# A change to a kernel

A Trainium2 kernel in Tile. Each change is traced through the code before it is run; then its result is given, and at the end why.

## The inputs

From the reference program:

~~~python
D_MODEL = 1024
BATCH = 1
SEQ = 1024
DEPTH = 1
DEC_BATCH = 8
DEC_SEQ = 4
PAST_LEN = 256
PAGE_SIZE = 128
HG_HEADS = 4
HG_DK = 128
HG_DV = 128
HG_WIDTH = HG_HEADS * HG_DV
HG_CHUNK = 64
AT_HEADS = 4
AT_DH = 128
AT_WIDTH = AT_HEADS * AT_DH
IDX_HEADS = 8
IDX_DIM = 64
IDX_SCALE = (IDX_HEADS * IDX_DIM) ** -0.5
TOPK_MAX = 256
Q_BLOCK = 128
D_FF = 4 * D_MODEL
EPS = 1e-6
_WIDTHS = (HG_HEADS * HG_DK, HG_HEADS * HG_DK, HG_WIDTH, HG_WIDTH,
           AT_WIDTH, AT_WIDTH, AT_WIDTH,
           IDX_HEADS * IDX_DIM, IDX_DIM, IDX_HEADS,
           D_MODEL, D_MODEL)
D_IN = sum(_WIDTHS)
kernel_name = "hgrn2_dsa_gated_hybrid_step"
_drawn_inputs = setup_inputs
def setup_inputs(seed: int = 0) -> dict:
    key = jax.random.key(seed)
    ks = jax.random.split(key, 24)
    n_pages = PAST_LEN // PAGE_SIZE
    n_used = DEC_BATCH * n_pages
    n_phys = n_used + n_used // 4
    nrm = lambda k, shape, s: jax.random.normal(k, shape, jnp.float32) * s
    page_table = jax.random.permutation(ks[0], n_phys)[:n_used].reshape(DEC_BATCH, n_pages).astype(jnp.int32)
    return {
        "x_prompt": nrm(ks[1], (BATCH, SEQ, D_MODEL), 1.0),
        "x_sample": nrm(ks[2], (DEC_BATCH, DEC_SEQ, D_MODEL), 1.0),
        "cache_k": nrm(ks[3], (DEPTH, n_phys, PAGE_SIZE, AT_HEADS, AT_DH), 1.0),
        "cache_v": nrm(ks[4], (DEPTH, n_phys, PAGE_SIZE, AT_HEADS, AT_DH), 1.0),
        "cache_idx_k": nrm(ks[5], (DEPTH, n_phys, PAGE_SIZE, IDX_DIM), 1.0),
        "state_hgrn": nrm(ks[6], (DEPTH, DEC_BATCH, HG_HEADS, HG_DK, HG_DV), 0.3),
        "page_table": page_table,
        "lb_logits": nrm(ks[7], (DEPTH + 1, HG_HEADS * HG_DK), 0.5),
        "w_in": nrm(ks[8], (DEPTH, D_MODEL, D_IN), D_MODEL ** -0.5),
        "hg_norm": 1.0 + nrm(ks[9], (DEPTH, HG_DV), 0.01),
        "w_a": nrm(ks[10], (DEPTH, HG_WIDTH, D_MODEL), HG_WIDTH ** -0.5),
        "w_b": nrm(ks[11], (DEPTH, AT_WIDTH, D_MODEL), AT_WIDTH ** -0.5),
        "w_o": nrm(ks[12], (DEPTH, D_MODEL, D_MODEL), D_MODEL ** -0.5),
        "norm1": 1.0 + nrm(ks[13], (DEPTH, D_MODEL), 0.01),
        "norm2": 1.0 + nrm(ks[14], (DEPTH, D_MODEL), 0.01),
        "w_up": nrm(ks[15], (DEPTH, D_MODEL, D_FF), D_MODEL ** -0.5),
        "w_down": nrm(ks[16], (DEPTH, D_FF, D_MODEL), D_FF ** -0.5),
        "norm_f": 1.0 + nrm(ks[17], (D_MODEL,), 0.01),
    }
def setup_inputs(seed=0):
    import zlib
    import numpy as np
    out = dict(_drawn_inputs(seed))
    spreads = {}
    factors = {'hg_norm': 8.0, 'norm1': 4.258, 'norm2': 6.559, 'norm_f': 5.688}
    for name, (base, spread) in spreads.items():
        noise = np.random.default_rng([zlib.crc32(name.encode()), seed]).standard_normal(out[name].shape)
        drawn = base * np.exp(spread * noise) if base else spread * noise
        out[name] = __import__('jax').numpy.asarray(drawn.astype(out[name].dtype))
    for name, factor in factors.items():
        out[name] = (out[name] * factor).astype(out[name].dtype)
    return out
~~~

## The kernel

This version passes the check below. Parts that the changes do not touch are left out, as marked.

~~~python
import collections
import itertools
from contextlib import ExitStack
import concourse.bass as bass
import concourse.tile as tile
from concourse import mybir
from concourse.masks import make_identity
from concourse._compat import with_exitstack
F32 = mybir.dt.float32
F32R = mybir.dt.float32r
BF16 = mybir.dt.bfloat16
I32 = mybir.dt.int32
AF = mybir.ActivationFunctionType
ALU = mybir.AluOpType
AX = mybir.AxisListType
PSUM = bass.MemoryType.PSUM
D = 1024
NP = 1024
NS = 32
T = NP + NS
CH = 352
NCH = 3
NTB = 9
EPS = 1e-6
NEG = -1.0e30
LOW = -3.0e38
IDX_SCALE = 512 ** -0.5
AT_SCALE = 128 ** -0.5
TOPK = 256
TOPK_S = 65
TOPK_GROUPS = (((7, 2), True), ((6,), True), ((5, 4, 3), False))
LEVELS = (64, 32, 16, 8, 4, 2, 1)
N_UNITS = 26
DOTS_S, DOTS_L = "sstts", "sstsstss"
CUTS = (0, 352, 704, 1056)
GROUPS, FIRST_W = ((0,), (1,), (2,), (3, 4), (5, 6), (7, 8)), 2
TH, TC = 528, 264
ORDER = ("P1", "P2", "P6", "P5", "P7", "P4", "P3")
NU, NPAIR = 16, 14
CUT = ((0, 2, 6, 10, 14), (0, 3, 7, 11, 14), (0, 4, 8, 12, 14), (0, 4, 8, 12, 14))
JOBS = [("up", i, 0, 4) for i in range(NU)] + [("down", m, CUT[m][r], CUT[m][r + 1]) for r in range(4) for m in range(4)]
NJ = len(JOBS)
TAKE = {p: (NU - 1, NU - 1, NU, NU + 1)[p] if p < 4 else max(j for j in range(NU, NJ) if JOBS[j][2] <= p - 4 < JOBS[j][3])
        for p in range(NPAIR)}
SEVEN = [(0, "P1")] + [(j + (q == "P1"), q) for j in range(NJ) for q in ("P2", "P6", "P5", "P7", "P1", "P4", "P3")
                       if not (j == NJ - 1 and q == "P1")]
PT_ON_V = ((4, 4), (5, 4), (6, 4), (7, 4))
SEQ = "Q0 L G G Q1 G G G G G G Q2 G G P A1 A0 q3 S G1 k1 G1 A2 G1 G1 G1 G1 A3 E"
PUMP, PUMP_A, WAIT_S = 6, (1, 1, 2), 2
RING_O, RING_G = 2, 4
C_HQ, C_HF, C_HI, C_HOG, C_AQ, C_AK, C_AV, C_IQ, C_IK, C_GA, C_GB = (
    0, 512, 1024, 1536, 2048, 2560, 3072, 3584, 4096, 4168, 5192)
class Ring:
    def __init__(self, units, n):
        self.units = units
        self.ids = [units.free.popleft() for _ in range(n)]
        self.i = 0
    def get(self, shape, dtype, name):
        u = self.ids[self.i % len(self.ids)]
        self.i += 1
        return self.units.pool.tile(shape, dtype, name=name, tag=f"u{u}", bufs=1)
    def close(self):
        self.units.free.extend(self.ids)
class Units:
    def __init__(self, pool, n):
        self.pool = pool
        self.free = collections.deque(range(n))
        self.owner = {}
    def get(self, shape, dtype, name, late=False):
        u = self.free.pop() if late else self.free.popleft()
        t = self.pool.tile(shape, dtype, name=name, tag=f"u{u}", bufs=1)
        self.owner[id(t)] = (u, t)
        return t
    def put(self, *tiles):
        for t in tiles:
            self.free.append(self.owner.pop(id(t))[0])
@with_exitstack
def hybrid_step(ctx: ExitStack, tc, x_prompt, x_sample, cache_k, cache_v, cache_idx_k, state_hgrn,
                page_table, lb_logits, w_in, hg_norm, w_a, w_b, w_o, norm1, norm2, w_up, w_down,
                norm_f, y_prompt, y_sample, k_prompt, v_prompt, idxk_prompt, state_prompt,
                k_sample, v_sample, idxk_sample, state_sample, dbg=None):
    nc = tc.nc
    dbg = dbg or {}
    cst = ctx.enter_context(tc.tile_pool(name="cst", bufs=1))
    big = ctx.enter_context(tc.tile_pool(name="big", bufs=1))
    wp = ctx.enter_context(tc.tile_pool(name="wp", bufs=2))
    sm = ctx.enter_context(tc.tile_pool(name="sm", bufs=1))
    up = ctx.enter_context(tc.tile_pool(name="up", bufs=1))
    psum = ctx.enter_context(tc.tile_pool(name="psum", bufs=2, space=PSUM))
    U = Units(up, N_UNITS)
    def ps_g(name):
        return psum.tile([128, 512], F32, name=name, tag="g", bufs=2)
    def ps_t(name):
        return psum.tile([128, 512], F32, name=name, tag="t", bufs=2)
    def ps_s(name):
        return psum.tile([128, 2, 512], F32, name=name, tag="s", bufs=2)
    def col(ap2d, n):
        return ap2d.rearrange("o (k p) -> p (o k)", p=128)
    ident = cst.tile([128, 128], F32, name="ident")
    make_identity(nc, ident)
    ones = cst.tile([128, 128], F32, name="ones")
    nc.vector.memset(ones, 1.0)
    xT_d = tc.dram_tile([8, 128, T], F32, name="xT_d")
    sg_d = tc.dram_tile([2, 8, 128, T], F32, name="sg_d")
    q_d = tc.dram_tile([NS, 4, 128], F32, name="q_d")
    o_d = tc.dram_tile([4, 128, T], F32, name="o_d")
    hh = big.tile([128, 8, T], F32R, name="hh", tag="hh")
    hl = big.tile([128, 8, T], F32R, name="hl", tag="hl")
    def wload(rows, c0, nk, m, name):
        raw = wp.tile([128, nk, m], F32, name=name + "r", tag="wr", bufs=1)
        nc.sync.dma_start(raw, rows[:, c0:c0 + m].rearrange("(k p) m -> p k m", p=128))
        wh = wp.tile([128, nk, m], F32R, name=name + "h", tag="wh", bufs=2)
        wl = wp.tile([128, nk, m], F32R, name=name + "l", tag="wl", bufs=2)
        with tc.high_priority():
            nc.scalar.copy(wh, raw)
            nc.vector.tensor_tensor(wl, raw, wh.bitcast(F32), op=ALU.subtract)
        return wh, wl
    def gemm3(ps, ws, xs):
        n = len(ws)
        for k in range(n):
            (wh, wl), (xh, xl) = ws[k], xs[k]
            nc.tensor.matmul(ps, wh, xh, start=(k == 0), stop=False)
            nc.tensor.matmul(ps, wh, xl, start=False, stop=False)
            nc.tensor.matmul(ps, wl, xh, start=False, stop=(k == n - 1))
    def proj(c0, m, name, evac, after=None, w=None):
        wh, wl = w or wload(w_in[0], c0, 8, m, name)
        for c, (a, b) in enumerate(zip(CUTS, CUTS[1:])):
            sl = slice(a, b)
            ps = ps_g(name)[:m, :b - a]
            gemm3(ps, [(wh[:, k, :], wl[:, k, :]) for k in range(8)],
                  [(hh[:, k, sl], hl[:, k, sl]) for k in range(8)])
            with tc.high_priority():
                evac(ps, sl, c)
            if after:
                after()
    def proj_two(ms):
        for c, (a, b) in enumerate(zip(CUTS, CUTS[1:])):
            sl = slice(a, b)
            for name, evac, (wh, wl) in ms:
                ps = ps_g(name)[:, :b - a]
                gemm3(ps, [(wh[:, k, :], wl[:, k, :]) for k in range(8)],
                      [(hh[:, k, sl], hl[:, k, sl]) for k in range(8)])
                with tc.high_priority():
                    evac(ps, sl, c)
    def rstd_of(ss, n, scale, name):
        rt = sm.tile([128, 3, 9], F32, name=name, tag="rs", bufs=2)
        v, r, t = (rt[:ss.shape[0], a, :n] for a in range(3))
        nc.vector.tensor_scalar(v, ss, scale, EPS, op0=ALU.mult, op1=ALU.add)
        nc.scalar.activation(r, v, AF.Sqrt)
        nc.vector.reciprocal(r, r)
        nc.vector.scalar_tensor_tensor(t, r, -0.5, r, op0=ALU.mult, op1=ALU.mult)
        nc.vector.tensor_tensor(t, t, v, op=ALU.mult)
        nc.vector.scalar_tensor_tensor(r, t, 1.5, r, op0=ALU.add, op1=ALU.mult)
        return r
    def bcast_cols(ps, rcol, n, name):
        dg = sm.tile([128, 128], F32, name=name, tag="dg", bufs=2)
        nc.vector.tensor_scalar(dg[:n, :n], ident[:n, :n], rcol, None, op0=ALU.mult)
        nc.tensor.matmul(ps, ones[:n, :], dg[:n, :n], start=True, stop=True)
    g1 = U.get([128, 1024], F32, "g1")
    nc.gpsimd.dma_start(g1, bass.AP(tensor=norm1.tensor, offset=norm1.offset, ap=[[0, 128], [1, D]]))
    def tok(tb):
        n = 128 if tb < 8 else NS
        return n, slice(tb * 128, tb * 128 + n)
    zc = cst.tile([128, 1], F32, name="zc")
    nc.scalar.activation(zc, ones[:, 0:1], AF.Sqrt)
    hr = Ring(U, 6)
    xts = []
    first_w = None
    for grp in GROUPS:
        ss = sm.tile([128, 3], F32, name="ssx", tag="ssx", bufs=3)
        if 8 in grp:
            nc.vector.memset(ss, 1.0)
        hts = []
        for a, tb in enumerate(grp):
            n, cs = tok(tb)
            xt = U.get([128, 1024], F32, "xt")
            src = x_prompt[0, cs, :] if tb < 8 else x_sample.rearrange("s q d -> (s q) d")
            if tb < 2:
                for e, q_ in enumerate((nc.sync, nc.scalar)):
                    q_.dma_start(xt[:, e * 512:(e + 1) * 512], src[:, e * 512:(e + 1) * 512])
            else:
                nc.sync.dma_start(xt[:n], src)
            ht = hr.get([128, 1024], F32, "ht")
            nc.scalar.activation(ht[:n], xt[:n], AF.Square, accum_out=ss[:n, a:a + 1])
            xts.append(xt)
            hts.append(ht)
        if not first_w and grp[-1] >= FIRST_W:
            first_w = [wload(w_in[0], C_HI, 8, 128, "whi"), wload(w_in[0], C_HOG, 8, 128, "whog")]
        rs = rstd_of(ss[:, :len(grp)], len(grp), 1.0 / D, "rsx")
        for a, tb in enumerate(grp):
            n, cs = tok(tb)
            ht = hts[a]
            nc.vector.scalar_tensor_tensor(ht[:n], xts[tb][:n], rs[:n, a:a + 1], g1[:n], op0=ALU.mult, op1=ALU.mult)
            pst = ps_s("hTp")
            pv = pst.rearrange("p a (b c) -> p (a b) c", c=128)
            for k in range(8):
                nc.tensor.transpose(pv[:, k, :n], ht[:n, k * 128:(k + 1) * 128], ident[:n, :n])
            nc.scalar.copy(hh[:, :, cs], pv[:, :, :n])
            nc.vector.tensor_tensor(hl[:, :, cs], pv[:, :, :n], hh[:, :, cs].bitcast(F32), op=ALU.subtract)
    U.put(g1)
    hr.close()
    nc.vector.tensor_scalar(zc, rs[:, 0:1], 0.0, None, op0=ALU.mult)
    idr = cst.tile([128, 128], F32, name="idr")
    nc.vector.tensor_scalar(idr, ident, zc, None, op0=ALU.add)
    for tb in range(NTB):
        n, cs = tok(tb)
        xT = U.get([128, 8, 128], F32, "xT")
        for k0 in (0, 4):
            pst = ps_t("xTp")
            for k in range(4):
                nc.tensor.transpose(pst[:, k * 128:k * 128 + n], xts[tb][:n, (k0 + k) * 128:(k0 + k + 1) * 128],
                                    idr[:n, :n])
            nc.scalar.copy(xT[:, k0:k0 + 4, :n], pst.rearrange("p (k t) -> p k t", k=4)[:, :, :n])
        U.put(xts[tb])
        nc.gpsimd.dma_start(xT_d[:, :, cs].rearrange("k p t -> p k t"), xT[:, :, :n])
        U.put(xT)
    g2 = cst.tile([128, 8], F32, name="g2")
    nc.gpsimd.dma_start(g2, col(norm2, 8))
    gn = cst.tile([128, 1], F32, name="gn")
    nc.gpsimd.dma_start(gn, hg_norm.rearrange("o p -> p o"))
    lbl = cst.tile([128, 2, 4], F32, name="lbl")
    nc.sync.dma_start(lbl, lb_logits.rearrange("r (h p) -> p r h", p=128))
    lbt = cst.tile([128, 4, 4], F32, name="lbt")
    lb, oml, lm, ls = lbt[:, 0, :], lbt[:, 1, :], lbt[:, 2, :], lbt[:, 3, :]
    nc.vector.tensor_scalar(lbl, lbl, zc, None, op0=ALU.add)
    nc.vector.tensor_tensor(lm, lbl[:, 0, :], lbl[:, 1, :], op=ALU.max)
    nc.vector.tensor_tensor(lb, lbl[:, 0, :], lm, op=ALU.subtract)
    nc.vector.tensor_tensor(oml, lbl[:, 1, :], lm, op=ALU.subtract)
    nc.scalar.activation(lbt[:, 0:2, :], lbt[:, 0:2, :], AF.Exp)
    nc.vector.tensor_tensor(ls, lb, oml, op=ALU.add)
    nc.vector.reciprocal(ls, ls)
    nc.vector.tensor_tensor(lb, lb, ls, op=ALU.mult)
    nc.vector.tensor_scalar(lb, lb, 1.1e-19, None, op0=ALU.max)
    nc.vector.tensor_tensor(oml, oml, ls, op=ALU.mult)
    trip = cst.tile([128, 256], BF16, name="trip")
    nc.gpsimd.memset(trip, 0.0)
    nc.gpsimd.affine_select(trip[:, 128:], trip[:, 128:], pattern=[[-1, 128]], compare_op=ALU.is_ge,
                            fill=NEG, base=0, channel_multiplier=1)
    mk_u = U.get([128, T], I32, "mk_u")
    smask = mk_u[:, :T // 2].bitcast(BF16)
    lmask = mk_u[:, T // 2:T // 2 + 448].rearrange("p (l t) -> p l t", t=64)
    pm = U.get([128, T], F32, "pm")
    pen_s = pm[:, 0:288]
    vs_t = pm[:32, 288:800].rearrange("p (h d) -> p h d", h=4)
    p2_ = pm[:, 800:992].bitcast(BF16)
    nc.gpsimd.memset(smask, 1.0)
    nc.gpsimd.memset(smask[:, :NP].rearrange("p (c t) -> p c t", t=128)[:, :, 0:1], 0.0)
    nc.gpsimd.memset(smask[:, NP:].rearrange("p (c t) -> p c t", t=4)[:, :, 0:1], 0.0)
    pidx = cst.tile([128, 1], I32, name="pidx")
    nc.gpsimd.iota(pidx, pattern=[[0, 1]], base=0, channel_multiplier=1)
    scr = U.get([128, T], I32, "scr")
    tix = scr[:, 0:64]
    nc.gpsimd.iota(tix, pattern=[[1, 64]], base=0, channel_multiplier=0)
    for li, B in enumerate(LEVELS):
        lg = B.bit_length() - 1
        t1 = scr[:, 64 * (li + 1):64 * (li + 2)]
        pp = sm.tile([128, 2], I32, name="pp", tag="pp", bufs=2)
        nc.vector.tensor_scalar(pp[:, 0:1], pidx, lg + 1, None, op0=ALU.logical_shift_right)
        nc.vector.tensor_scalar(pp[:, 1:2], pidx, 2 * B - 1, None, op0=ALU.bitwise_and)
        nc.vector.tensor_scalar(pp[:, 1:2], pp[:, 1:2], float(B), 1000.0, op0=ALU.is_gt, op1=ALU.mult)
        nc.vector.tensor_tensor(pp[:, 0:1], pp[:, 0:1], pp[:, 1:2], op=ALU.add)
        nc.vector.tensor_scalar(t1, tix, lg, None, op0=ALU.logical_shift_right)
        nc.vector.tensor_tensor(lmask[:, li, :], t1, pp[:, 0:1].to_broadcast([128, 64]), op=ALU.is_equal)
    rep = cst.tile([32, 4, 32], F32, name="rep")
    nc.vector.tensor_copy(rep, ident[:32, :32][:, None, :].to_broadcast([32, 4, 32]))
    blk8 = cst.tile([32, 8], F32, name="blk8")
    sp4 = scr[:32, 512:576].rearrange("p (a b) -> p a b", a=2)
    pen_n = cst.tile([32, 32], F32, name="pen_n")
    nc.vector.tensor_scalar(sp4[:, 0, 0:1], pidx[:32], 2, None, op0=ALU.logical_shift_right)
    nc.vector.tensor_scalar(sp4[:, 1, :], tix[:32, :32], 2, None, op0=ALU.logical_shift_right)
    nc.vector.tensor_tensor(blk8, tix[:32, :8], sp4[:, 0, 0:1].to_broadcast([32, 8]), op=ALU.is_equal)
    nc.vector.tensor_tensor(pen_n, sp4[:, 1, :], sp4[:, 0, 0:1].to_broadcast([32, 32]), op=ALU.is_equal)
    nc.gpsimd.affine_select(pen_n, pen_n, pattern=[[-1, 32]], compare_op=ALU.is_ge, fill=0.0, base=0,
                            channel_multiplier=1)
    nc.vector.tensor_scalar(pen_n, pen_n, -1.0, -NEG, op0=ALU.add, op1=ALU.mult)
    U.put(scr)
    ptb = cst.tile([128, 16], I32, name="ptb")
    nc.gpsimd.dma_start(ptb, bass.AP(tensor=page_table.tensor, offset=page_table.offset,
                                     ap=[[0, 128], [1, 16]]))
    ids = cst.tile([128, 16], I32, name="ids")
    nc.vector.tensor_scalar(ids, ptb, 128.0, None, op0=ALU.mult)
    nc.vector.tensor_tensor(ids, ids, pidx.to_broadcast([128, 16]), op=ALU.add)
    ck_rows = cache_k.rearrange("a n p h d -> (a n p) (h d)")
    cv_rows = cache_v.rearrange("a n p h d -> (a n p) (h d)")
    ci_rows = cache_idx_k.rearrange("a n p d -> (a n p) d")
    def gather(dst, rows, j):
        nc.gpsimd.indirect_dma_start(out=dst, out_offset=None, in_=rows,
                                     in_offset=bass.IndirectOffsetOnAxis(ap=ids[:, j:j + 1], axis=0))
    ATs = [cst.tile([128, 32], F32, name=f"ATs{i}") for i in range(2)]
    AT = U.get([128, 8, 128], F32, "AT")
    nc.gpsimd.memset(AT, 0.0)
    for a in ATs:
        nc.gpsimd.memset(a, 0.0)
    er = Ring(U, 3)
    Qls = U.get([128, 2, T // 2], F32, "Qls")
    gates = [(w, j) for w in range(2) for j in range(8)]
    def gate_tile(after=None):
        w, j = gates.pop(0)
        def ev(ps, sl, c):
            gst = sm.tile([128, CH], F32, name="gst", tag="c352", bufs=2)
            nc.scalar.copy(gst, ps)
            nc.scalar.dma_start(sg_d[w, j][:, sl], gst)
        proj((C_GA, C_GB)[w] + j * 128, 128, "wgt", ev, after)
    def tail(h, pov, pos, sil):
        so = sm.tile([128, 9], F32, name="so", tag="so", bufs=2)
        nc.vector.memset(so, 1.0)
        sq = sm.tile([128, 128], F32, name="sq", tag="dg", bufs=2)
        for c in range(8):
            nc.scalar.activation(sq, pov[:, c, :], AF.Square, accum_out=so[:, c:c + 1])
        os_ = sm.tile([128, 2, NS], F32, name="os_", tag="os_", bufs=2)
        nc.scalar.copy(os_[:, 0, :], pos[:, :32])
        nc.vector.tensor_tensor(os_[:, 1, :], os_[:, 0, :], os_[:, 0, :], op=ALU.mult)
        psr = ps_t("oss")
        nc.tensor.matmul(psr[:NS, 0:1], os_[:, 1, :], ones[:, 0:1], start=True, stop=True)
        nc.vector.tensor_copy(so[:NS, 8:9], psr[:NS, 0:1])
        rs = rstd_of(so, 9, 1.0 / 128, "rso")
        on = U.get([128, 8, 128], F32, "on")
        nc.vector.tensor_tensor(on, pov, rs[:, :8][:, :, None].to_broadcast([128, 8, 128]), op=ALU.mult)
        psb = ps_s("oT")
        pbv = psb.rearrange("p a (b c) -> p (a b) c", c=128)
        for c in range(8):
            nc.tensor.transpose(pbv[:, c, :], on[:, c, :], ident)
        U.put(on)
        psb2 = ps_t("orbs")
        bcast_cols(psb2[:, :NS], rs[:NS, 8:9], NS, "dgo")
        o = U.get([128, T], F32, f"o{h}")
        nc.vector.scalar_tensor_tensor(o[:, :NP], psb.rearrange("p a b -> p (a b)"), gn, sil[:, :NP],
                                       op0=ALU.mult, op1=ALU.mult)
        nc.vector.scalar_tensor_tensor(o[:, NP:], os_[:, 0, :], gn, psb2[:, :NS], op0=ALU.mult, op1=ALU.mult)
        nc.vector.tensor_tensor(o[:, NP:], o[:, NP:], sil[:, NP:], op=ALU.mult)
        U.put(sil)
        nc.gpsimd.dma_start(o_d[h], o)
        U.put(o)
    tails = []
    for h in range(4):
        vT = U.get([128, T], F32, "vT")
        def ev_og(ps, sl, c):
            sg_ = sm.tile([128, CH], F32, name="sgo", tag="c352", bufs=2)
            sg_ = sg_[:, :sl.stop - sl.start]
            nc.scalar.activation(sg_, ps, AF.Sigmoid)
            nc.vector.tensor_tensor(sil[:, sl], ps, sg_, op=ALU.mult)
        def ev_i(ps, sl, c):
            nc.scalar.copy(vT[:, sl], ps)
        if h == 0:
            sil = U.get([128, T], F32, "sil")
            proj_two([("whi", ev_i, first_w[0]), ("whog", ev_og, first_w[1])])
        else:
            proj(C_HI + h * 128, 128, "whi", ev_i)
        vk = U.get([128, 8, 128], F32, "vk")
        vks = sm.tile([32, 128], F32, name="vks", tag="s128", bufs=2)
        def to_tok(srcT, dst, dst_s):
            pst = ps_s("tokp")
            pv = pst.rearrange("p a (b c) -> p (a b) c", c=128)
            for tb in range(8):
                nc.tensor.transpose(pv[:, tb, :], srcT[:, tb * 128:(tb + 1) * 128], ident)
            nc.scalar.copy(dst, pv)
            pq = ps_t("toks")
            nc.tensor.transpose(pq[:32, :128], srcT[:, NP:], ident)
            nc.vector.tensor_copy(dst_s, pq[:32, :128])
        to_tok(vT, vk, vks)
        U.put(vT)
        if tails:
            tail(*tails.pop())
        if h:
            sil = U.get([128, T], F32, "sil")
            proj(C_HOG + h * 128, 128, "whog", ev_og)
        q = U.get([128, T], F32, "q")
        proj(C_HQ + h * 128, 128, "whq", lambda ps, sl, c: nc.scalar.copy(q[:, sl], ps))
        b = U.get([128, T], F32, "b")
        kk = U.get([128, T], F32, "kk")
        def ev_f(ps, sl, c):
            nc.scalar.activation(b[:, sl], ps, AF.Sigmoid)
            nc.scalar.activation(kk[:, sl], ps, AF.Sigmoid, scale=-1.0)
        proj(C_HF + h * 128, 128, "whf", ev_f)
        nc.vector.tensor_scalar(b, b, oml[:, h:h + 1], lb[:, h:h + 1], op0=ALU.mult, op1=ALU.add)
        nc.vector.tensor_scalar(kk, kk, oml[:, h:h + 1], None, op0=ALU.mult)
        nc.scalar.activation(b, b, AF.Ln)
        nc.vector.tensor_tensor_scan(b, smask, b, 0.0, op0=ALU.mult, op1=ALU.add)
        kp = U.get([128, T], F32, "kp")
        bp = b[:, :NP].rearrange("p (c t) -> p c t", t=128)
        bs = b[:, NP:].rearrange("p (c t) -> p c t", t=4)
# ... lines 382 to 387 left out
        KT = U.get([128, 8, 128], F32, "KT")
        KTs = sm.tile([32, 128], F32, name="KTs", tag="s128", bufs=2)
# ... lines 390 to 393 left out
        S = U.get([128, 8, 128], F32, "S")
# ... lines 395 to 424 left out
        d0 = sm.tile([128, 2, NS], F32, name="d0", tag="os_", bufs=2)[:, 0, :16]
# ... lines 426 to 429 left out
        for li, B in enumerate(LEVELS):
            n = T if B <= 2 else NP
            E = er.get([128, T], F32, "E")
# ... lines 433 to 450 left out
            def mov(c0, c1, B=B, qv=qv, Ql=Ql):
                return Ql[:, c0 // 2:c1 // 2] if B > 1 else qv[:, c0 // 2:c1 // 2, 1, 0]
# ... lines 453 to 505 left out
    for t0, t1_ in ((0, 5), (5, 9)):
        ps = ps_t("tkp")
        for tb in range(t0, t1_):
            n = 128 if tb < 8 else NS
            nc.tensor.transpose(ps[:n, (tb - t0) * 72:(tb - t0 + 1) * 72],
                                ikT[:72, tb * 128:tb * 128 + n], ident[:72, :72])
        m = min(t1_, 8) - t0
        nc.vector.tensor_copy(tk[:, t0:t0 + m, :].rearrange("p a b -> p (a b)"), ps[:, :m * 72])
# ... lines 514 to 517 left out
    iw = cst.tile([128, 9, 8], F32, name="iw")
    nc.vector.tensor_scalar(iw[:, :8, :], tk[:, :8, 64:72], IDX_SCALE, None, op0=ALU.mult)
    nc.vector.tensor_scalar(iw[:NS, 8, :], tk[:NS, 8, 64:72], IDX_SCALE, None, op0=ALU.mult)
    kis = cst.tile([64, NS], F32, name="kis")
# ... lines 522 to 531 left out
        def ev(ps, sl, c, j=j, sk=sk, ql_=ql_):
            for e in range(2):
                pp_ = slice(e * 64, e * 64 + 64)
                nc.scalar.copy(sk[e][pp_, sl], ps[pp_])
                nc.vector.tensor_tensor(ql_[pp_, sl], ps[pp_], sk[e][pp_, sl].bitcast(F32), op=ALU.subtract)
            if c == 2:
                nc.scalar.copy(qis[:, j, :], ps[:, CH - NS:])
# ... lines 539 to 547 left out
    SC = {i: t[:, o:o + (i + 1) * 128] for i, (t, o) in sct.items()}
    rr = Ring(U, 3)
    for i in range(2, 8):
        L = (i + 1) * 128
# ... lines 552 to 586 left out
    def sample_select():
# ... lines 588 to 639 left out
        if "sco" in dbg:
            nc.sync.dma_start(dbg["sco"], sco)
        for rnd in range(8):
            m8 = sm.tile([32, 8], F32, name="m8", tag="m8", bufs=2)
# ... lines 644 to 647 left out
        m8 = sm.tile([32, 8], F32, name="m8", tag="m8", bufs=2)
# ... lines 649 to 660 left out
        if "pen_s" in dbg:
            nc.sync.dma_start(dbg["pen_s"], pen_s)
    p76 = U.get([128, 2048], BF16, "p76", late=True)
    p543 = U.get([128, 2048], BF16, "p543", late=True)
    pen_units = [p76, p543]
    PEN = {0: trip[:, 128:], 1: trip, 2: p2_, 3: p543[:, 1408:1920], 4: p543[:, 768:1408], 5: p543[:, :768],
# ... lines 667 to 669 left out
    def topk_steps(blocks, gname, on_act):
        nb = len(blocks)
        k = float(TOPK)
        st = cst.tile([128, 6, nb], I32, name="bst" + gname)
        tkf = cst.tile([128, 7, nb], F32, name="tkf" + gname)
# ... lines 675 to 677 left out
        def count(s, op, out):
            for a, i in enumerate(blocks):
                L = (i + 1) * 128
                nc.vector.tensor_scalar(jkD[:, 0, :L], SC[i], s if isinstance(s, float) else s[:, a:a + 1], 0.0,
                                        op0=op, op1=ALU.add, accum_out=out[:, a:a + 1])
        def signs(src):
            for a, i in enumerate(blocks):
                nc.scalar.activation(jkA[:, 0, :(i + 1) * 128], src(i), AF.Sign, bias=thr[:, a:a + 1],
                                     accum_out=cnt[:, a:a + 1])
            nc.vector.tensor_tensor(ge, cnt, kn, op=ALU.is_ge)
# ... lines 688 to 731 left out
        for a, i in enumerate(blocks):
            L = (i + 1) * 128
# ... lines 734 to 747 left out
    def pump(n):
        for _ in range(n):
            while topk:
                g_ = topk.popleft()
                try:
                    next(g_)
                except StopIteration:
                    continue
                topk.append(g_)
                break
    qsT = cst.tile([128, 4, NS], F32, name="qsT")
    ksT = cst.tile([128, 4, NS], F32, name="ksT")
    aos = cst.tile([128, 128], F32, name="aos")
    late = cst.tile([128, 1], F32, name="late")
    def attn_head(h, qT, kT, vt):
        for i in range(8):
            L = (i + 1) * 128
# ... lines 765 to 771 left out
            mx = sm.tile([128, 4], F32, name="mx", tag="mx", bufs=3)
# ... lines 773 to 790 left out
    def softmax_rows(s_, mx):
        nc.vector.tensor_scalar(mx[:, 1:2], mx[:, 0:1], -AT_SCALE, None, op0=ALU.mult)
        nc.scalar.activation(s_, s_, AF.Exp, bias=mx[:, 1:2], scale=AT_SCALE, accum_out=mx[:, 2:3])
        nc.vector.reciprocal(mx[:, 3:4], mx[:, 2:3])
        nc.vector.tensor_scalar(s_, s_, mx[:, 3:4], None, op0=ALU.mult)
    def sample_scores():
        s_ = su[:, 512:800]
        sT = su[:, 0:256].rearrange("p (a t) -> p a t", a=2)
        def fetch(i):
            qb = rq.get([128, 2, 512], F32, "qb")
            nc.gpsimd.dma_start(qb.rearrange("p a b -> p (a b)"),
                              q_d[i * 2:i * 2 + 2].rearrange("q h d -> (q h d)")[None, :].to_broadcast([128, 1024]))
            if i % 2 == 0:
                kpg.append(rk.get([128, 2, 512], F32, "kpg"))
                for pg in range(2):
                    gather(kpg[-1][:, pg, :], ck_rows, i + pg)
            return qb
# ... lines 808 to 832 left out
        mx = sm.tile([128, 4], F32, name="mx", tag="mx", bufs=3)
# ... lines 834 to 851 left out
        def fetch(s):
            raw[s] = (rv if s % 2 else rp).get([128, 2, 512], F32, "vpg")
            for pg in range(2):
                gather(raw[s][:, pg, :], cv_rows, 2 * s + pg)
        def part(s):
            vh, vl = rk.get([128, 2, 512], F32R, "vsh"), rq.get([128, 2, 512], F32R, "vsl")
            nc.scalar.copy(vh, raw[s])
            nc.vector.tensor_tensor(vl, raw[s], vh.bitcast(F32), op=ALU.subtract)
            parts[s] = vh, vl
# ... lines 861 to 894 left out
    def q_rows(h, ps_):
        psq = ps_("qsp")
        nc.tensor.transpose(psq[:NS, :128], qsT[:, h, :], ident)
        qts = sm.tile([32, 128], F32, name="qts", tag="s128", bufs=2)
        with tc.high_priority():
            nc.scalar.copy(qts, psq[:NS, :128])
        nc.sync.dma_start(q_d[:, h, :], qts)
    def q_of(h):
        qT = U.get([128, T], F32, "qT")
        proj(C_AQ + h * 128, 128, "waq", lambda ps, sl, c: nc.scalar.copy(qT[:, sl], ps))
        pump(PUMP)
        nc.scalar.copy(qsT[:, h, :], qT[:, NP:])
        if h == 3:
            q_rows(3, ps_g)
        return qT
    def kv_of(h, after=None):
# ... lines 911 to 915 left out
        kts = sm.tile([32, 128], F32, name="kts", tag="s128", bufs=2)
# ... lines 917 to 929 left out
    def qkv(h):
        kv = kv_of(h)
        return (q_of(h),) + kv
    QKV, q3, sample = [], None, iter(())
    def sample_pump(n):
        for _ in range(n):
            next(sample, None)
    def merge():
        ma = big.tile([128, 8, T], F32, name="ma", tag="hl")
        sgr = Ring(U, 3)
        orr = Ring(U, RING_O)
        for c in range(NCH):
            sl = slice(c * CH, (c + 1) * CH)
            for a2 in range(2):
                or_ = orr.get([128, 2, CH], F32, "or")
                nc.sync.dma_start(or_, o_d[a2 * 2:a2 * 2 + 2, :, sl].rearrange("a p t -> p a t"))
                for a in range(2):
                    with tc.high_priority():
# ... lines 948 to 985 left out
    def branch(wy, xs, w, name, evac, sgr):
        for j2 in range(4):
            yh, yl = wload(wy, j2 * 256, 4, 256, name)
            for jj in range(2):
                j = j2 * 2 + jj
                sg_ = sgr.get([128, T], F32, name + "sg")
                nc.sync.dma_start(sg_, sg_d[w, j])
                nc.scalar.activation(sg_, sg_, AF.Sigmoid, scale=late if w == 0 and j < 2 else 1.0)
                ms = slice(jj * 128, (jj + 1) * 128)
# ... lines 995 to 1001 left out
    def ev_a(j, sl, c, sg_, py):
        nc.vector.tensor_tensor(ma[:, j, sl], py, sg_, op=ALU.mult)
# ... lines 1004 to 1008 left out
    AO = [a[0] for a in QKV]
    mh = big.tile([128, 8, T], F32R, name="mh", tag="hh")
# ... lines 1011 to 1018 left out
    M = [None] * 8
    def ev_b(j, sl, c, sg_, py):
        if c == 0:
            M[j] = (mh[:, j, :], U.get([128, T], F32R, f"ml{j}"))
        mt = sm.tile([128, CH], F32, name="mt", tag="c352b", bufs=2)
        nc.vector.tensor_tensor(mt, py, sg_, op=ALU.mult)
        nc.vector.tensor_tensor(mt, mt, ma[:, j, sl], op=ALU.add)
        nc.scalar.copy(M[j][0][:, sl], mt)
        nc.vector.tensor_tensor(M[j][1][:, sl], mt, M[j][0][:, sl].bitcast(F32), op=ALU.subtract)
# ... lines 1028 to 1037 left out
    h2a = big.tile([128, 8, 2, TH], F32R, name="h2a", tag="hl")
    OPS = {}
    def rb_chunk(psb, sl):
        nc.tensor.matmul(psb, ones, sqs[:, sl], start=True, stop=True)
        v = sm.tile([128, CH], F32, name="v2", tag="c352", bufs=2)
        t = sm.tile([128, CH], F32, name="t2", tag="c352b", bufs=2)
        r = sqs[:, sl]
        nc.vector.tensor_scalar(v, psb, 1.0 / D, EPS, op0=ALU.mult, op1=ALU.add)
        nc.scalar.activation(r, v, AF.Sqrt)
        nc.vector.reciprocal(r, r)
        nc.vector.scalar_tensor_tensor(t, r, -0.5, r, op0=ALU.mult, op1=ALU.mult)
        nc.vector.tensor_tensor(t, t, v, op=ALU.mult)
        nc.vector.scalar_tensor_tensor(r, t, 1.5, r, op0=ALU.add, op1=ALU.mult)
    def split(dst, src, sl):
        nc.scalar.copy(dst[:, 0, sl], src)
        nc.vector.tensor_tensor(dst[:, 1, sl], src, dst[:, 0, sl].bitcast(F32), op=ALU.subtract)
    def combine(kp, h0, h1, dst):
        for c in range(2):
            sl = slice(c * TC, (c + 1) * TC)
            lo, hi = sl, slice(TH + c * TC, TH + (c + 1) * TC)
            ta = sm.tile([128, CH], F32, name="ta", tag="c352", bufs=2)[:, :TC]
            tb_ = sm.tile([128, CH], F32, name="tb", tag="c352b", bufs=2)[:, :TC]
# ... lines 1060 to 1070 left out
    def w_raw(j, h):
# ... lines 1072 to 1076 left out
        else:
            r = wp.tile([128, 4, 256], F32, name="w1r", tag="wr", bufs=1)
        if kind == "up":
            src = w_up[0][h * 512:(h + 1) * 512, i * 256:(i + 1) * 256].rearrange("(k p) m -> p k m", p=128)
        else:
            src = w_down[0][k0 * 256:k1 * 256, i * 256:(i + 1) * 256].rearrange("(k e p) m -> e p k m", e=2, p=128)[h]
        nc.sync.dma_start(r[:, :k1 - k0], src)
        raw.setdefault(j, []).append(r)
    X1 = {}
    raw = {}
    for j in (0, 4, 1, 5, 2, 6, 3, 7):
# ... lines 1088 to 1094 left out
        for c in range(NCH):
# ... lines 1096 to 1103 left out
            else:
                sq = sm.tile([128, CH], F32, name="sq1", tag="c352", bufs=2)
                nc.scalar.activation(sq, x1[:, sl], AF.Square)
                nc.gpsimd.tensor_tensor(sqs[:, sl], sqs[:, sl], sq, op=ALU.add)
        nc.sync.dma_start(x1_d[j], x1)
        if j == 7:
            for t in M:
# ... lines 1111 to 1116 left out
            h2b = big.tile([128, 8, 2, TH], F32R, name="h2b", tag="hh")
# ... lines 1118 to 1135 left out
    def parts(j):
        n = JOBS[j][3] - JOBS[j][2]
        a11, a21, a12, a22 = (raw[j][h][:, :n, e * 128:(e + 1) * 128] for h in range(2) for e in range(2))
        return {"P1": a11, "P2": a12, "P6": s12[:, 1, :n], "P5": s12[:, 0, :n], "P7": a21, "P4": a22, "P3": a12,
                "a21": a21}
    def w_sum(j, n):
        p = parts(j)
        o, x, y, op = (("P5", "a21", "P4", ALU.add), ("P6", "P5", "P1", ALU.subtract),
                       ("P7", "P1", "a21", ALU.subtract), ("P3", "P2", "P6", ALU.subtract))[n]
        with tc.high_priority():
            nc.vector.tensor_tensor(p[o], p[x], p[y], op=op)
    def w_split(g):
        j, q = SEVEN[g]
        n = JOBS[j][3] - JOBS[j][2]
        if g % 6 < 4:
            w = wp.tile([128, 2, 4, 128], F32R, name="w" + q, tag=("wl", "wh")[g % 6 // 2], bufs=2)
        else:
            w = wus.get([128, 2, 4, 128], F32R, "w" + q)
        src = parts(j)[q]
        with tc.high_priority():
            nc.scalar.copy(w[:, 0, :n], src)
            nc.vector.tensor_tensor(w[:, 1, :n], src, w[:, 0, :n].bitcast(F32), op=ALU.subtract)
        W[g] = w
# ... lines 1159 to 1167 left out
    def bank(j, q, c):
        if q in ("P1", "P6", "P7", "P4"):
            if (j, 0) not in BANK:
                t = ps_s("pua")
                BANK[j, 0] = [t[:, e, :TC] for e in range(2)]
            return BANK[j, 0][c]
        k = 1 if q == "P2" else 2
        if (j, k) not in BANK:
            BANK[j, k] = [(ps_g("pub") if k == 1 else ps_t("puc"))[:, :TC] for _ in range(2)]
        return BANK[j, k][c]
    def product(g, c, ks):
        j, q = SEVEN[g]
        ps = bank(j, q, c)
        sl = slice(c * TC, (c + 1) * TC)
        k0, k1 = JOBS[j][2:]
        for k in ks:
            x, w = OPS[(k0 + k) % 4, q], W[g]
            for n_, (a, b) in enumerate(((0, 0), (0, 1), (1, 0))):
                nc.tensor.matmul(ps, w[:, a, k], x[:, b, sl], start=(q in "P1P2P5" and k == n_ == 0),
                                 stop=(k == k1 - k0 - 1 and n_ == 2), skip_group_check=True)
    def relu2(j, e, sl, scaled):
        t = hd[j][e][:, sl]
        if not scaled:
            nc.vector.scalar_tensor_tensor(t, t, 0.0, rb2[:, sl], op0=ALU.max, op1=ALU.mult)
        nc.scalar.activation(t, t, AF.Square)
    def op_load(p, q):
        o = OPS[p % 4, q]
        nc.sync.dma_start(o[:, 1].bitcast(F32), hc_d[p, ORDER.index(q)])
    def op_split(p, q):
        o = OPS[p % 4, q]
        nc.scalar.activation(o[:, 0], o[:, 1].bitcast(F32), AF.Copy, scale=hold)
        nc.vector.tensor_tensor(o[:, 1], o[:, 1].bitcast(F32), o[:, 0].bitcast(F32), op=ALU.subtract)
    def combos(i):
# ... lines 1201 to 1205 left out
        for q, src in (("P5", tt[:, 0]), ("P6", tt[:, 1]), ("P7", h0[:, HI])):
            nc.sync.dma_start(dst[q], src)
        for c, tag in enumerate(("c352", "c352b")):
            sl = slice(c * TC, (c + 1) * TC)
            t4 = sm.tile([128, CH], F32, name="t4", tag=tag, bufs=2)[:, :TC]
            nc.vector.tensor_tensor(t4, h1[:, sl], tt[:, 1, sl], op=ALU.subtract)
            nc.sync.dma_start(dst["P4"][:, sl], t4)
    def last_w(m2):
        r = wp.tile([128, 4, 256], F32, name="wdr", tag="wr", bufs=1)
        nc.sync.dma_start(r, w_down[0, NPAIR * 256:, m2 * 256:(m2 + 1) * 256].rearrange("(k p) m -> p k m", p=128))
        wh, wl = (U.get([128, 4, 256], F32R, n_) for n_ in ("wdh", "wdl"))
        nc.scalar.copy(wh, r)
        nc.vector.tensor_tensor(wl, r, wh.bitcast(F32), op=ALU.subtract)
        return wh, wl
# ... lines 1220 to 1224 left out
    LO, HI = slice(0, TH), slice(TH, T)
    late_ops = collections.defaultdict(list)
    hold = None
    def ones_after(eng, src):
        one = sm.tile([128, 1], F32, name="one", tag="one", bufs=4)
        eng.tensor_scalar(one, src, 1.0, 1.0, op0=ALU.max, op1=ALU.min)
        return one
    for g, (j, q) in enumerate(SEVEN):
# ... lines 1233 to 1271 left out
        if kind == "up":
            if q in ("P2", "P7", "P4", "P3"):
                e, sl = {"P2": (0, LO), "P7": (1, HI), "P4": (1, LO), "P3": (0, HI)}[q]
                relu2(j, e, sl, q == "P4")
                if i >= NPAIR and q in ("P4", "P3"):
                    nc.sync.dma_start(hid_d[2 * (i - NPAIR) + e], hd[j][e])
                elif i < NPAIR and q != "P3":
                    nc.sync.dma_start(hc_d[i, ORDER.index({"P2": "P1", "P7": "P3", "P4": "P2"}[q])], hd[j][e][:, sl])
            if q == "P3" and i < NPAIR:
                combos(i)
# ... lines 1282 to 1291 left out
        elif q in ("P4", "P3"):
            e = int(q == "P4")
            nc.gpsimd.dma_start(x1_d[2 * i + e], hd[j][e], accum_op=ALU.add)
            if j >= NJ - 4 and q == "P3":
# ... lines 1296 to 1299 left out
                for m in back:
                    X1[m] = U.get([128, T], F32, f"x1_{m}")
                    (nc.sync if m >= 4 else nc.gpsimd).dma_start(X1[m], x1_d[m])
                if j == NJ - 3:
                    HD = [tuple(h2b[:, 4 * a + e].rearrange("p a t -> p (a t)") for a in range(2)) for e in range(4)]
                    for e in range(4):
                        nc.sync.dma_start(HD[e][1].bitcast(F32), hid_d[e])
                    U.free.append(y1.ids.pop())
                    y1.i = 0
# ... lines 1309 to 1321 left out
    nf = U.get([128, 1024], F32, "nf")
    nc.gpsimd.dma_start(nf, bass.AP(tensor=norm_f.tensor, offset=norm_f.offset, ap=[[0, 128], [1, D]]))
    def final(tb):
        n = 128 if tb < 8 else NS
        cs = slice(tb * 128, tb * 128 + n)
        if tb == 4:
            hf = [ps_t("yTa"), ps_t("yTb")]
        else:
# ... lines 1330 to 1334 left out
        ss = sm.tile([128, 2], F32, name="ssx", tag="ssx", bufs=3)
# ... lines 1336 to 1341 left out
        for e in range(2):
            fs = slice(e * 512, (e + 1) * 512)
            nc.vector.scalar_tensor_tensor(y[:n, fs], hf[e][:n], rs, nf[:n, fs], op0=ALU.mult, op1=ALU.mult)
        dst = y_prompt[0, cs, :] if tb < 8 else y_sample.rearrange("s q d -> (s q) d")
        nc.sync.dma_start(dst, y[:n])
        U.put(y)
    def down(wh, wl, ms, HD, x1, sl):
        ps = ps_g("pd")[:, :sl.stop - sl.start]
        gemm3(ps, [(wh[:, k, ms], wl[:, k, ms]) for k in range(4)],
              [(HD[k][0][:, sl], HD[k][1][:, sl]) for k in range(4)])
        with tc.high_priority():
            nc.vector.tensor_tensor(x1[:, sl], x1[:, sl], ps, op=ALU.add)
    for t0, t1_, tbs in ((0, 512, (0, 1, 2, 3)), (768, T, (6, 7, 8)), (512, 768, (4, 5))):
        for m in range(8):
            down(*ws[m // 2], slice((m % 2) * 128, (m % 2 + 1) * 128), HD, X1[m], slice(t0, t1_))
        for tb in tbs:
            final(tb)
_INS = ['x_prompt', 'x_sample', 'cache_k', 'cache_v', 'cache_idx_k', 'state_hgrn', 'page_table',
        'lb_logits', 'w_in', 'hg_norm', 'w_a', 'w_b', 'w_o', 'norm1', 'norm2', 'w_up', 'w_down', 'norm_f']
_OUTS = [((1, 1024, 1024), 'float32'), ((8, 4, 1024), 'float32'), ((1, 1, 1024, 4, 128), 'float32'),
         ((1, 1, 1024, 4, 128), 'float32'), ((1, 1, 1024, 64), 'float32'), ((1, 1, 4, 128, 128), 'float32'),
         ((1, 8, 4, 4, 128), 'float32'), ((1, 8, 4, 4, 128), 'float32'), ((1, 8, 4, 64), 'float32'),
         ((1, 8, 4, 128, 128), 'float32')]
def kernel(**inputs):
# ... lines 1366 to 1372 left out
    for name in _INS:
# ... lines 1374 to 1377 left out
        args.append(nc.dram_tensor(f"in_{name}_dram", a.shape, _mybir.dt.from_np(a.dtype), kind="ExternalInput").ap())
    for i, (shape, dtype) in enumerate(_OUTS):
        dt = _mybir.dt.from_np(_np.dtype(dtype))
        args.append(nc.dram_tensor(f"out_{i}_dram", shape, dt, kind="ExternalOutput").ap())
# ... lines 1382 to 1386 left out
~~~

## The check

Each version is built for the chip and then run in the instruction-level simulator with its race detector on. The run must end, and the outputs must be finite and agree with the reference within bounds. A version can fail by a data race, a semaphore race, a deadlock, NaN or inf, wrong values, a read of memory that it has not written, or a refusal by the build. The simulator fills memory that was never written with NaN and refuses most reads of bytes that still belong to an earlier tile. Tile gives a tile its slot at its first write; tiles of one tag take their slots in the order in which the code first writes them, while other ready work may be reordered; a deadlock over slots is found when the kernel is built.

## Change 1, to the kernel above

~~~diff
--- before.py
+++ after.py
@@ -157,7 +157,6 @@
         nc.vector.tensor_scalar(dg[:n, :n], ident[:n, :n], rcol, None, op0=ALU.mult)
         nc.tensor.matmul(ps, ones[:n, :], dg[:n, :n], start=True, stop=True)
     g1 = U.get([128, 1024], F32, "g1")
-    nc.gpsimd.dma_start(g1, bass.AP(tensor=norm1.tensor, offset=norm1.offset, ap=[[0, 128], [1, D]]))
     def tok(tb):
         n = 128 if tb < 8 else NS
         return n, slice(tb * 128, tb * 128 + n)
@@ -178,6 +177,8 @@
             if tb < 2:
                 for e, q_ in enumerate((nc.sync, nc.scalar)):
                     q_.dma_start(xt[:, e * 512:(e + 1) * 512], src[:, e * 512:(e + 1) * 512])
+                if tb == 0:
+                    nc.sync.dma_start(g1, bass.AP(tensor=norm1.tensor, offset=norm1.offset, ap=[[0, 128], [1, D]]))
             else:
                 nc.sync.dma_start(xt[:n], src)
             ht = hr.get([128, 1024], F32, "ht")
~~~

### Trace

1. Hunk 1 deletes the `nc.gpsimd.dma_start(g1, ...)` that stood directly after `g1 = U.get([128, 1024], F32, "g1")`. Hunk 2 adds the same transfer as `nc.sync.dma_start(g1, ...)` inside `if tb < 2`, under `if tb == 0`, after the two half-row loads of `xt`. Touched: tile `g1` (pool `up`, one tag, bufs=1), the DRAM input `norm1`, and the SP queue instead of the Pool queue. No PSUM bank, shape or index changes, and no hand-written semaphore exists here.

2. Is the new statement executed exactly once? `GROUPS` is `((0,), (1,), (2,), (3, 4), (5, 6), (7, 8))`. First trip: grp = (0,), a = 0, tb = 0, so `tb < 2` holds, both halves of `xt` are issued, then `tb == 0` holds and `g1` is loaded. Second trip: tb = 1, the half loads go out and the inner test is false. Middle trip: grp = (3, 4), the `else` branch runs `nc.sync.dma_start(xt[:n], src)`. Last trip: grp = (7, 8), also `else`. The `else` still pairs with `if tb < 2`, since the new `if` is indented one level deeper, after the `for e, q_` loop. One load, on the first trip.

3. Is `g1` written before its first read? The reader is `nc.vector.scalar_tensor_tensor(ht[:n], xts[tb][:n], rs[:n, a:a + 1], g1[:n], ...)`, in the second `for a, tb in enumerate(grp)` loop of each group. For group (0,), the first inner loop, with the DMA, finishes before that second loop is traced. So the write precedes the read in code order, and the dependency is a RAW that Tile turns into a wait on the DMA's completion. The write covers all 128 partitions and 1024 columns, so `g1[:n]` is wholly written for n = 128 and n = 32.

4. Do the names resolve? `g1` is bound in the enclosing function above the loop; `norm1` is a parameter; `bass` is imported. Inside the loop `src`, `e`, `q_` are loop names and none shadows them.

5. Is the operand legal on SP? The source pattern `[[0, 128], [1, D]]` reads D = 1024 fp32 per row with a zero step over 128 rows. The Trainium skill's DMA page lets a source repeat as a broadcast, and ties only accumulate, dtype cast and, on the other side, transpose to one issuer. F32 to F32 without accumulate is a plain copy, suitable for HWDGE. The outermost dimension is 128 on both sides, giving k = 16; one 4096-byte run per row is a few descriptors per engine, far below 65,535.

6. Can the slot order deadlock? `U.get` picks the unit number at call time, so `g1` still pops the first free unit, then `hr = Ring(U, 6)` takes the next six, then `xt` units follow. All unit numbers are as before. `g1`'s tag holds no earlier tile at that point: `U` is freshly built with 26 units and nothing called `U.get` earlier. So the first write waits on no release. Only its place among first writes moves, after `xt` for tb = 0, which is another tag. Nine `xt` + 6 + 1 = 16 units, within 26.

7. Could SP's in-order queue close a cycle? Before `g1` on SP stands one half of `xt` for tb 0, into a fresh slot. After it come later `xt` loads and `wload` raws with `tag="wr", bufs=1`. The second `wload` raw waits for the first raw's copy and subtract, which depend on neither `g1` nor any later SP transfer. `g1` itself waits for nothing, so nothing behind it is held forever.

8. What of the removed Pool DMA: did anything rely on it? `make_identity(nc, ident)` stays, and later Pool DMAs (`xT_d`, `g2`, `gn`) have their own tiles. The waits on the old `g1` load went to the VectorE reader and to the next owner of the unit. `U.put(g1)` comes after the last group, and the unit's next tile waits on the readers, generated from the same tile history.

9. Does the value change? The same 1024 norm weights are broadcast into the same fp32 bytes; the arithmetic of `ht` and everything after is untouched. Two DMAs on one queue are not completion-ordered, but `xt` and `g1` are disjoint tiles and `norm1` is read only, so no ordering between them is needed.

10. Weighing: the omitted lines do not contain these statements, as the region from `g1` to `U.put(g1)` is printed whole. No fault appeared. The riskiest new access is the VectorE read of `g1[:n]` in group (0,), closed by the load standing in the earlier inner loop at tb = 0 with a Tile dependency. The forecast is that the version passes, with the load merely issued from another queue.

Verdict before the run: it passes the check (chance of passing: 97 in 100).

### Result

The version passed the check. It also gave the right result on a Trainium2 chip.

## Why change 1 passed

A near version read memory that it had not written, or went out of bounds:

~~~text
RuntimeError: Attempt to read data for sbuf tensor g1_88 (id: 10) accessed memory that's uninitialized
~~~

From that version to this one:

~~~diff
--- before.py
+++ after.py
@@ -178,6 +178,6 @@
                 for e, q_ in enumerate((nc.sync, nc.scalar)):
                     q_.dma_start(xt[:, e * 512:(e + 1) * 512], src[:, e * 512:(e + 1) * 512])
-                if tb == 1:
-                    nc.scalar.dma_start(g1, bass.AP(tensor=norm1.tensor, offset=norm1.offset, ap=[[0, 128], [1, D]]))
+                if tb == 0:
+                    nc.sync.dma_start(g1, bass.AP(tensor=norm1.tensor, offset=norm1.offset, ap=[[0, 128], [1, D]]))
             else:
                 nc.sync.dma_start(xt[:n], src)
~~~

The weak point is the first read of `g1`. In group (0,), the second inner loop runs `nc.vector.scalar_tensor_tensor(ht[:n], xts[tb][:n], rs[:n, a:a + 1], g1[:n], ...)`. The load is now inside the tile loop, so it must be traced in that group's first inner loop. `if tb == 0:` does this: with `GROUPS` starting `((0,), (1,), ...)`, tb 0 is loaded in the first trip, before that trip's multiply. Tile then sees write before read and makes VectorE wait on the DMA.

The near version had `if tb == 1:`. Its load was traced in the second group, after group (0,) had already read `g1`. The read had no earlier write to depend on, which fits the message that `g1_88` "accessed memory that's uninitialized"; the reader is likely the group (0,) multiply, since the message names only the tensor.

The near diff also moves the load from `nc.scalar` to `nc.sync`. The DMA page makes both HWDGE issuers of a plain copy, so the queue does not explain the failure. The deciding rule comes from the code's trace order and Tile's tracking of tile accesses.

The trace in hindsight. The forecast was right. Step 3 decided it: it found the reader in the second inner loop of group (0,) and the load in the first inner loop of the same group, which is the distinction the near version lost. Step 2 supports it by showing that the load runs once, at tb 0. Recounted: 1 + 6 + 9 = 16 units of 26, and 1024 fp32 columns make a 4096-byte row, 8 rows per engine at k = 16. The result settles the doubts over slot order and the SP queue in steps 6 and 7, and the chip result agrees with the broadcast copy being legal on SP. No step rested on left-out lines.

To carry over. When a one-time load moves into a loop under an index test, run the first trip by hand and check that the test fires, in code order, before that trip's first read of the tile; otherwise the read has no write to wait for.
